# A change to a kernel

A Trainium2 kernel in raw Bass. Each change is traced through the code before it is run; then its result is given, and at the end why.

## The inputs

From the reference program:

~~~python
D_MODEL = 2048
BATCH = 1
SEQ = 256
DEPTH = 2
N_A_LAYERS = max(DEPTH // 2, 1)
N_B_LAYERS = DEPTH - N_A_LAYERS
SSM_EXPAND = 2
D_INNER = SSM_EXPAND * D_MODEL
SSM_HEAD_DIM = 64
SSM_HEADS = D_INNER // SSM_HEAD_DIM
SSM_GROUPS = 8
D_STATE = 128
D_CONV = 4
CHUNK = 128
GN = SSM_GROUPS * D_STATE
CONV_DIM = D_INNER + 2 * GN
D_IN_PROJ = D_INNER + CONV_DIM + SSM_HEADS
ATT_HEAD_DIM = 64
ATT_HEADS = D_MODEL // ATT_HEAD_DIM
KV_HEADS = 4
Q_PER_KV = ATT_HEADS // KV_HEADS
Q_WIDTH = ATT_HEADS * ATT_HEAD_DIM
KV_WIDTH = KV_HEADS * ATT_HEAD_DIM
WINDOW = 128
ROT_DIM = ATT_HEAD_DIM // 4
ROPE_THETA = 500000.0
ALPHA = (2.0 * DEPTH) ** 0.25
BETA = (8.0 * DEPTH) ** -0.25
EPS = 1e-5
DEPTH_2 = 1
N_MIXERS = 2
GRID_W = 64
NA_HEADS = 16
NA_HEAD_DIM = D_MODEL // NA_HEADS
WIN_H = 8
WIN_W = 16
ML_PROJ_FACTOR = 2
ML_INNER = ML_PROJ_FACTOR * D_MODEL
ML_HEADS = 4
ML_HEAD_DIM = ML_INNER // ML_HEADS
ML_QKV_BLOCK = 4
ML_CONV_K = 4
ML_CHUNK = 64
MLP_HIDDEN = 4 * D_MODEL
def setup_inputs(seed=0):
    out = dict(first_inputs(seed))
    for name, value in second_inputs(seed + 1).items():
        if name != "x":
            out[name + "_2"] = value
    return out
def setup_inputs(seed=0):
    import zlib
    import numpy as np
    out = dict(_drawn_inputs(seed))
    spreads = {}
    factors = {'a_conv_b': 5.252,
     'a_norm_w': 7.383,
     'kv_b': 8.0,
     'b_q_bias': 8.0,
     'b_sinks': 8.0,
     'norm_mix_2': 7.775,
     'norm_mlp_2': 9.415,
     'na_q_gain_2': 8.0,
     'na_k_gain_2': 8.0,
     'na_rel_bias_2': 2.903}
    for name, (base, spread) in spreads.items():
        noise = np.random.default_rng([zlib.crc32(name.encode()), seed]).standard_normal(out[name].shape)
        drawn = base * np.exp(spread * noise) if base else spread * noise
        out[name] = __import__('jax').numpy.asarray(drawn.astype(out[name].dtype))
    for name, factor in factors.items():
        out[name] = (out[name] * factor).astype(out[name].dtype)
    return out
~~~

## The kernel

This version passes the check below. Parts that the changes do not touch are left out, as marked.

~~~python
import numpy as np
import concourse.bass as bass
from concourse import mybir
from concourse.alu_op_type import AluOpType as ALU
from contextlib import ExitStack
F32 = mybir.dt.float32
F32R = mybir.dt.float32r
I32 = mybir.dt.int32
ACT = mybir.ActivationFunctionType
AX = mybir.AxisListType
P = 128
T = 256
D = 2048
# ... lines 14 to 18 left out
SPAN = 40
# ... lines 20 to 28 left out
def constants():
# ... lines 30 to 32 left out
    before = np.where(i[None, :] <= i[:, None], 0.0, NEG)
# ... lines 34 to 38 left out
    c[:, 640:768] = np.where(i[None, :] > i[:, None], 0.0, NEG)
# ... lines 40 to 42 left out
NH, NL = 5, 8
PAUSES = {("ao", 0, 12): 1, ("ao", 0, 14): 1}
class Unit:
    def __init__(self, stage, n, src, first, nk, feat=False, apart=None):
        self.stage, self.n, self.src, self.first, self.nk, self.feat, self.apart = stage, n, src, first, nk, feat, apart
        self.rows = 4 if feat else 2
        self.tiles = nk // self.rows
def plan():
    units, slots = [], []
    def unit(*args, **kw):
        units.append(Unit(*args, **kw))
        return [(len(units) - 1, j) for j in range(units[-1].tiles)]
    def held_back(a, b, *others):
        for part in (a[:-2], b[:-2], a[-2:], b[-2:], *others):
            slots.extend(part)
# ... lines 58 to 60 left out
    def features(stage, n, src):
        return unit(stage, n, src, 4 * n, 16, feat=True)
# ... lines 63 to 65 left out
    held_back(*[unit("ao", n, "w_ao", 16 * n, 32, apart="end" if n == 3 else None) for n in range(4)])
    slots.extend(unit("kv", 0, "w_kv", 0, 16, apart="start"))
    for n in range(4):
        slots.extend(unit("q", n, "w_bi", 8 * n, 16))
    for n in range(8):
        slots.extend(features("gate", n, "w_gate"))
    held_back(*[unit("bo", n, "w_bo", 8 * n, 16, apart="end" if n == 3 else None) for n in range(4)])
    for n in range(3):
        slots.extend(unit("v2", n, "w_qkv", 8 * n, 16, apart=None if n else "start"))
    for n in range(4):
        slots.extend(unit("k2", n, "w_qkv", 32 + 16 * n, 16))
        slots.extend(unit("q2", n, "w_qkv", 40 + 16 * n, 16))
    slots.extend(unit("v2", 3, "w_qkv", 24, 16))
    held_back(*[unit("o", n, "w_o", 8 * n, 16) for n in range(4)])
    for half in range(2):
        for n in range(8):
            slots.extend(unit("w1", 8 * half + n, "w_1", 8 * (8 * half + n), 16))
        held_back(*[unit("w2", 4 * half + n, "w_2", 64 * half + 16 * n, 32, apart="end" if half and n == 3 else None) for n in range(4)])
    visits = []
    i = 0
    while i < len(slots):
        u, j = slots[i]
        n = units[u].tiles
        for _ in range(PAUSES.get((units[u].stage, units[u].n, j), 0)):
            visits.append((i, None, []))
        def some(t, parts, *of):
            return [(i + m, 2 * (j + m) + h, t, p) for m in of for h in range(2) for p in parts]
        if units[u].feat:
            if i == 0:
                products = [(i, h, b, p) for h in range(4) for p in range(3) for b in range(2)]
            else:
                products = [(i, 4 * j + h, b, p) for p in ((3, 2) if j % 2 == 0 or i < 8 else (2, 3)) for h in range(4) for b in range(2)]
            visits.append((i, None, products))
        elif units[u].apart == "start" and j == 0:
            third = some(0, [1], 2)
            visits.append((i, i + 3, some(0, [0], 0, 1) + some(0, [1], 0, 1) + some(0, [2], 0, 1)))
            lows = some(0, [2], 2, 3)
            visits.append((i, i + 3, some(0, [0], 2) + third[:1] + some(0, [0], 3) + lows[:1]))
            visits.append((i, i + 3, lows[1:] + third[1:]))
            visits.append((i, i + 4, some(1, [0], 0) + some(1, [1], 0) + some(1, [2], 0)))
            visits.append((i, i + 4, some(1, [0], 1) + some(1, [1], 1) + some(0, [1], 3) + some(1, [2], 1)))
            visits.append((i + 1, i + 5, some(1, [0], 2, 3) + some(1, [1], 2, 3)))
            visits.append((i + 2, i + 6, some(1, [2], 2, 3)))
            i += 3
# ... lines 110 to 116 stand in the diff
        else:
            visits.append((i, None, [(i, k, t, p) for k in (2 * j, 2 * j + 1) for t in range(2) for p in range(3)]))
        i += 1
    return units, slots, visits
def marks(units, slots, visits):
    last = {}
    for v, (_, _, products) in enumerate(visits):
        for m, (i, k, t, p) in enumerate(products):
# ... lines 125 to 140 stand in the diff
    sync, high, low = out[0]
    for z in (sync, high, low):
        z.extend([("x", 0, 1), ("w", 0, 0), ("x", 1, 3), ("w", 0, 1)])
    on = {"fetched": 1, "high": 1, "low": 1}
    def advance(orders, done, reach, limit=None):
        sync, high, low = orders
        while on["low"] < min(on["high"], limit or n):
            low.append(("w", on["low"], None))
            on["low"] += 1
        while on["fetched"] < min(n, reach):
            i = on["fetched"]
            if i in (2, 4, 6):
                for z in orders:
                    z.append(("x", 2 * i, 4))
            sync.append(("w", i, None))
            on["fetched"] += 1
            if i < done + NH:
                high.append(("w", i, None))
                on["high"] += 1
        while on["high"] < min(on["fetched"], done + NH):
            high.append(("w", on["high"], None))
            on["high"] += 1
    for i in range(1, 4):
        advance(out[0], 0, i + 1)
    done = 0
    for orders, (i, limit, _) in zip(out, visits):
        done = min(i, done + 2)
# ... lines 168 to 174 stand in the diff
ORDER = [(g, n) for g in range(GROUPS) for n in ("B", "C", "x0", "x1", "x2", "x3", "z0", "z1", "z2", "z3")]
def ended(stage, n, half=1):
    return AT[INDEX[stage, n], half]
def scan_at(g):
    return ended("in", ORDER.index((g, "x3")) // 2) + (8 if g else 11)
def quad_at(Q):
    return ended("q", 0) + 6 + 5 * Q
def turned_tiles():
    return [((0, 1), (0,)), ((2, 3), (0,)), ((4, 5, 6, 7), (0,)), ((0, 1), (1,)), ((2, 3), (1,)), ((4, 5), (1,)), ((6, 7), (1,)),
            ((8, 9), (0, 1)), ((10, 11), (0, 1)), ((12, 13), (0, 1)), ((14, 15), (0, 1))]
TURNED = turned_tiles()
TURNED_AT = {(k, t): n + 1 for n, (ks, ts) in enumerate(TURNED) for k in ks for t in ts}
SEMS = ("act", "dve",
        "second", "high", "low", "aside", "weights", "x_high", "x_low",
        "par", "cst", "wd", "wd_high", "wd_low", "cwb",
        "ones", "dt_raw", "dt_in", "dt_e", "dt_al", "dt", "dt_t", "dt_tok", "da", "cum_ps", "cum_sb", "decs", "cum_out", "cum_in",
        "part", "sum", "ev", "conv", "tanh", "made", "cb_ps", "cb", "x_turned", "x_stored", "x_loaded", "xc", "dec", "mm", "y_ps", "ysum", "gated", "sq", "ssum", "ms", "rr", "rr_ps", "yn",
        "y_high", "y_low",
        "xres", "x1_out", "x1_in", "gb", "kvb", "res", "centred", "ln_ps", "ln_ev", "ln_high", "ln_low", "affine", "cols", "pos", "rope",
        "kv", "krows", "kt_ps", "kt", "qb0", "qb1", "qadd", "roped", "qt_ps", "qt", "sc_ps", "sm", "es", "e_es", "ex", "pn", "p_turned", "p_stored0", "p_stored1", "p_loaded0", "p_loaded1", "o_ps", "ot",
        "gpart", "gsum", "g_tanh", "g_z", "g_high", "g_low",
        "squares", "r1", "r2", "v2", "zeros", "bias0", "bias1", "hsq", "hr", "hn", "kq_ps", "kq_t", "k_turned", "k_stored", "k_loaded", "s2_ps", "s2", "nm2", "ex2", "pn2", "p2_ps", "p2", "edges", "o2_ps",
        "o_high", "o_low", "x3r", "x3_ps", "x3_high", "x3_low",
        "relu", "h_turned", "h_stored", "h_loaded", "h_high", "h_low", "w2r", "out")
class Waits:
    def __init__(self, eng, own=None):
        self.eng, self.mine, self.seen, self.told = eng, own, {}, 0
    def wait_ge(self, sem, n):
        if self.seen.get(sem.name, 0) < n:
            self.eng.wait_ge(sem, n)
            self.seen[sem.name] = n
# ... lines 206 to 209 left out
class Side:
    def __init__(self):
        self.work = []
    def at(self, visit, steps):
        self.work.append([visit, steps])
# ... lines 215 to 225 left out
def build(nc, a):
    ctx = ExitStack()
    with ctx:
        S = {name: ctx.enter_context(nc.semaphore("s_" + name)) for name in SEMS}
# ... lines 230 to 234 left out
        class Region:
            def __init__(self, at, n):
                self.at, self.end = at, at + n
            def __call__(self, name, shape, dt=F32):
# ... lines 239 to 241 left out
                assert self.at <= self.end, (name, self.at, self.end)
                return t
        ps = ctx.enter_context(nc.psum_tensor("ps", [P, 8, 512], F32))
        ring = Region(0, 4096 * (NH + NL))
        whi = ring("whi", [P, NH, 1024], F32R)
# ... lines 247 to 249 left out
        XT, YT = ring.end, ring.end + 32768
        KEEP = YT + 65536
        RES = KEEP + 6400
# ... lines 253 to 261 left out
        res = Region(RES, 16384)("res", [P, 2, D])
# ... lines 263 to 361 left out
        r2 = small[:, 130:132]
# ... lines 363 to 367 left out
        def banks(u):
            return (0, 1) if u % 2 == 0 else (2, 3)
        def main_and_rest(u):
            b = banks(u)[0]
# ... lines 372 to 390 left out
        def halves(i):
            return [slice(0, 512), slice(512, 1024)] if i == 0 else [slice(0, 1024)]
# ... lines 393 to 404 left out
        def quad_spans():
            return (0, slice(0, P)), (1, slice(P, 384))
# ... lines 407 to 416 left out
        def sync_program(eng):
            w = Waits(eng)
            side = Side()
            def fetch(kind, i, n):
                if kind == "x":
                    k = slice(i, i + n)
                    eng.dma_start(xraw[:, k, :], a["xt"][:, k, :]).then_inc(s_x[chunk(i)], 16)
                    return
                c = halves(i)[n or 0]
                if i >= NL:
                    w.wait_ge(S["weights"], USED[i - NL])
                u, j = SLOTS[i]
                eng.dma_start(raw[:, i % NL, c], a[UNITS[u].src][UNITS[u].first + j, :, c]).then_inc(S["second"] if n else s_raw[i % NL], 16)
            def store(n, t):
                c = slice(512 * n, 512 * n + 512)
# ... lines 432 to 437 stand in the diff
                eng.dma_start(p_way[n, :, :], p_squares[pr][:, :]).then_inc(S[f"p_stored{pr}"], 16)
                yield 2
                w.wait_ge(S[f"p_stored{pr}"], 16 * (Q + 1))
                w.wait_ge(S["o_ps"], 2 * (Q - 1) + pr + 1)
                blocks = p_way[n, :, :].rearrange("(i b) (c x) -> c b i x", i=4, c=4)
                for c in range(4):
                    eng.dma_start(pts[pr][32 * c:32 * c + 32, :, :, :, :].rearrange("p i m k a -> p i (m k a)"), blocks[c]).then_inc(S[f"p_loaded{pr}"], 16)
                yield
            def turned_keys(n):
                w.wait_ge(S["k_turned"], n + 1)
                eng.dma_start(k_way[n, :, :], k_squares[:, :]).then_inc(S["k_stored"], 16)
# ... lines 449 to 454 left out
                yield
            def turned_hidden(U):
                w.wait_ge(S["h_turned"], U + 1)
                eng.dma_start(h_way[U, :, :], h_squares[:, :]).then_inc(S["h_stored"], 16)
                yield 3
                w.wait_ge(S["h_stored"], 16 * (U + 1))
                w.wait_ge(S["h_low"], U)
                blocks = h_way[U, :, :].rearrange("(i a) (c x) -> c a i x", i=4, c=4)
                for c in range(4):
                    eng.dma_start(h_rows[32 * c:32 * c + 32, :, :], blocks[c]).then_inc(S["h_loaded"], 16)
                yield
# ... lines 466 to 477 stand in the diff
                if v == 4:
                    eng.dma_start(par[:, :], a["par"]).then_inc(S["par"], 16)
                    eng.dma_start(cst[:, :], a["cst"]).then_inc(S["cst"], 16)
# ... lines 481 to 487 stand in the diff
                i = ASIDE[layer]
                w.wait_ge(S["high"], high_at(i))
                eng.tensor_tensor(wlo[:, i % NL, 0:512], raw[:, i % NL, 0:512], whi[:, i % NH, 0:512].bitcast(F32), ALU.subtract).then_inc(S["aside"], 1)
                for n in range(3):
                    at = 11 * layer + n
                    ks, _ = TURNED[n]
                    o = slice(ks[0], ks[-1] + 1), slice(0, P)
                    w.wait_ge(S["ln_high"], at + 1)
                    eng.tensor_tensor(xlo[:, o[0], o[1]], lnt[:, at % 4, 0:P * len(ks)].rearrange("p (k t) -> p k t", k=len(ks)),
                                      xhi[:, o[0], o[1]].bitcast(F32), ALU.subtract).then_inc(S["ln_low"], 1)
            eng.memset(ones[:, :], 1.0).then_inc(S["ones"], 1)
# ... lines 499 to 514 left out
            eng.dma_start(res[:, :, :], a["x"]).then_inc(S["xres"], 16)
# ... lines 516 to 526 left out
            for n in range(4):
                c = slice(512 * n, 512 * n + 512)
                for row in range(2):
                    eng.dma_start(x1_way[:, c].rearrange("(c t r) d -> r c t d", t=2, r=2)[row], res[64 * row:64 * row + 64, :, c]).then_inc(S["x1_out"], 16)
                w.wait_ge(S["x1_out"], 32 * (n + 1))
                eng.dma_start(res[:, :, c], x1_way[:, c].rearrange("(t p) d -> p t d", t=2)).then_inc(S["x1_in"], 16)
# ... lines 533 to 543 left out
        def scalar_program(eng):
# ... lines 545 to 551 left out
            def high(kind, i, n):
                if kind == "x":
                    k = slice(i, i + n)
# ... lines 555 to 559 left out
                if i >= NH:
                    w.wait_ge(S["weights"], USED[i - NH])
                copy(whi[:, i % NH, c], raw[:, i % NL, c]).then_inc(S["high"], 1)
# ... lines 563 to 573 left out
            def copy_others(u, out, columns=False):
                w.wait_ge(S["weights"], END[u, 0])
                w.wait_ge(S["weights"], END[u, 1])
# ... lines 577 to 580 left out
            def in_proj(n):
# ... lines 582 to 584 left out
                copy_others(INDEX["in", n], sums[:, n % 2, :, :]).then_inc(S["part"], 1)
# ... lines 586 to 633 left out
            def turned(layer, n):
# ... lines 635 to 637 left out
                buf, bank = lnt[:, at % 4, :], ps[:, 4 + at % 4, :]
# ... lines 639 to 644 left out
                for j, k in enumerate(ks):
                    scale, shift = (R("g0", k), R("b0", k)) if layer == 0 else (gm[:, k:k + 1], bm[:, k:k + 1])
                    last = act(ACT.Identity, buf[:, j * width:j * width + width], bank[:, j * width:j * width + width], scale=scale, bias=shift)
                last.then_inc(S["ln_ev"], 1)
# ... lines 649 to 651 left out
            def square(c):
                for t in range(2):
                    m = 2 * c + t
                    w.wait_ge(S["squares"], m)
                    act(ACT.Square, junk[:, :], res[:, t, 512 * (c % 4):512 * (c % 4) + 512], accum_out=sqs[:, t, c % 4:c % 4 + 1]).then_inc(S["squares"], 1)
# ... lines 657 to 671 left out
            def keys():
                yield 7
                for half in range(2):
                    w.wait_ge(S["kt_ps"], half + 1)
                    copy(kt[:, 2 * half:2 * half + 2, :], ps[:, 4 + half, :].rearrange("p (h t) -> p h t", h=2)).then_inc(S["kt"], 1)
                    yield
            def queries(g):
                w.wait_ge(S["sc_ps"], 8 * g)
                for half in range(2):
                    w.wait_ge(S["qt_ps"], 2 * g + half + 1)
                    copy(qT[:, 2 * half:2 * half + 2, :], ps[:, 4 + half, :].rearrange("p (j t) -> p j t", j=2), scale=0.125).then_inc(S["qt"], 1)
# ... lines 683 to 697 left out
            def gates(n):
# ... lines 699 to 701 left out
                copy_others(INDEX["gate", n], gate[:, n % 2, 0, :].rearrange("p (k t) -> p k t", k=2), columns=True).then_inc(S["gpart"], 1)
# ... lines 703 to 709 left out
            def values(n):
                u = INDEX["v2", n]
                w.wait_ge(S["r1"], 1)
                for t in range(2):
                    w.wait_ge(S["weights"], END[u, t])
                    act(ACT.Identity, v2[:, t, 512 * n:512 * n + 512], ps[:, banks(u)[t], :], scale=r1[:, t:t + 1]).then_inc(S["v2"], 1)
                yield
            def head_norm(m):
                u = INDEX[("k2", "q2")[m % 2], m // 2]
                yield
                w.wait_ge(S["squares"], 8)
                for t in range(2):
                    for h in range(4):
                        c = 4 * t + h
                        w.wait_ge(S["weights"], END[u, t])
                        w.wait_ge(S["hsq"], 8 * m + c)
                        act(ACT.Square, junk[:, 0:P], ps[:, banks(u)[t], h * P:h * P + P], accum_out=hs[:, c:c + 1]).then_inc(S["hsq"], 1)
# ... lines 727 to 732 left out
                for t in range(2):
                    for h in range(4):
                        c = 4 * t + h
                        act(ACT.Identity, kq[:, m % 2, t, h * P:h * P + P], ps[:, banks(u)[t], h * P:h * P + P], scale=hr[:, c:c + 1]).then_inc(S["hn"], 1)
                    yield 1 if t == 0 else 6 if m % 2 == 0 else 3
                w.wait_ge(S["s2_ps"], 4 * (m // 2))
                for half in range(2):
                    if m % 2 == 0:
                        w.wait_ge(S["r1"], 3)
                        w.wait_ge(S["k_loaded"], 64 * (m // 2 + 1))
                        act(ACT.Identity, kT2[:, :, half * P:half * P + P].rearrange("p h (i a) -> p h i a", i=4), k_rows[:, :, half, :, :].rearrange("p i h a -> p h i a"), scale=gqk).then_inc(S["kq_t"], 1)
                    else:
                        w.wait_ge(S["kq_ps"], m + half)
                        o = ps[:, 4 + half, :]
                        copy(qT2[:, 2 * half:2 * half + 2, :], o.rearrange("p (j t) -> p j t", j=2)).then_inc(S["kq_t"], 1)
            def near(n):
# ... lines 749 to 766 left out
                def part(m):
                    k = 4 * n + m
                    w.wait_ge(S["o2_ps"], 4 * n + m + 2)
                    both, hi, _ = parts_of_o(k)
# ... lines 771 to 776 left out
                part(0)
                yield
                part(2)
            def into_x(n):
                yield 3
                for half in range(2):
                    w.wait_ge(S["x3_ps"], 2 * n + half + 1)
                    for i in range(2):
                        k = 4 * n + 2 * half + i
                        act(ACT.Identity, xhi[:, k, :], ps[:, 4 + (2 * n + half) % 4, i * T:i * T + T], scale=R("mlp", k)).then_inc(S["x3_high"], 1)
# ... lines 787 to 790 left out
            def hidden(U):
                u = INDEX["w1", U]
                yield
                w.wait_ge(S["h_turned"], U)
                for t in range(2):
                    w.wait_ge(S["weights"], END[u, t])
                    act(ACT.Relu, rl[:, t, :], ps[:, banks(u)[t], :]).then_inc(S["relu"], 1)
                yield 9
                if U >= 8:
                    w.wait_ge(S["weights"], END[INDEX["w2", 3], 1])
# ... lines 801 to 832 left out
            side.rest(len(VISITS) - 1)
        def vector_program(eng):
# ... lines 835 to 843 left out
            def stt(out, x, s, op, y, op2):
                return eng.scalar_tensor_tensor(out, x, s, y, op, op2)
            def low(kind, i, n):
                if kind == "x":
                    k = slice(i, i + n)
# ... lines 849 to 851 left out
                c = slice(512, 1024) if i in ASIDE else halves(i)[n or 0]
                w.wait_ge(S["high"], high_at(i, n))
                tt(ALU.subtract, wlo[:, i % NL, c], raw[:, i % NL, c], whi[:, i % NH, c].bitcast(F32)).then_inc(S["low"], 1)
# ... lines 855 to 860 left out
            def better(out, t1, t2, q):
# ... lines 862 to 866 left out
                return stt(out, t1, 1.5, ALU.add, out, ALU.mult)
            def time_steps():
# ... lines 869 to 892 left out
                for n in range(7, 0, -1):
                    w.wait_ge(mine, q)
                    q = own(stt(p, p, 1.0 / (2 * n + 1), ALU.add, s2, ALU.mult))
# ... lines 896 to 898 left out
                q = own(stt(p, p, 1.0, ALU.add, s, ALU.mult))
                w.wait_ge(mine, q)
                stt(dt, p, 2.0, ALU.mult, mx, ALU.add).then_inc(S["dt"], 1)
# ... lines 902 to 916 left out
            def rope_tables():
# ... lines 918 to 936 left out
                for bits in (9, 21, 33):
                    cs.append(float(np.round(two_pi * 2.0 ** bits) / 2.0 ** bits))
                    two_pi -= cs[-1]
                cs.append(float(np.float32(two_pi)))
                x = ang
                for part, c in ((kh, cs[0]), (kh, cs[1]), (kl, cs[0]), (kh, cs[2]), (kl, cs[1]), (kl, cs[2]), (kh, cs[3])):
                    w.wait_ge(mine, q)
                    q = own(stt(r, part, -c, ALU.mult, x, ALU.add))
# ... lines 945 to 951 left out
                for n in range(1, 17):
                    fact.append(fact[-1] * n)
# ... lines 954 to 956 left out
                for n in (13, 11, 9, 7, 5, 3):
                    w.wait_ge(mine, qs)
                    qs = own(stt(sn, sn, (-1.0) ** ((n - 1) // 2) / fact[n], ALU.add, h2, ALU.mult))
                    w.wait_ge(mine, qc)
                    qc = own(stt(cn, cn, (-1.0) ** ((n + 1) // 2) / fact[n + 1], ALU.add, h2, ALU.mult))
                yield
                w.wait_ge(mine, qs)
                qs = own(stt(sn, sn, 1.0, ALU.add, r, ALU.mult))
                w.wait_ge(mine, qc)
                qc = own(stt(cn, cn, -0.5, ALU.add, h2, ALU.mult))
# ... lines 967 to 969 left out
                q = own(stt(sin.rearrange("p t f -> p (t f)"), sn, 2.0, ALU.mult, cn, ALU.mult))
# ... lines 971 to 991 left out
            def in_proj(n):
                yield 2 if n else 1
                w.wait_ge(S["part"], n + 1)
                add_parts(INDEX["in", n], sums[:, n % 2, :, :]).then_inc(S["sum"], 1)
                yield 2 if n else 3
                last = {}
                for s in (1, 2, 3):
                    for b in convs[n]:
                        t, _ = taps(*blocks_of[n][b])
# ... lines 1001 to 1003 left out
                        w.wait_ge(mine, last.get(b, 0))
                        i = stt(z[:, s:T], sums[:, n % 2, b, 0:T - s], t[3 - s], ALU.mult, z[:, s:T], ALU.add)
                        if s == 3:
                            i.then_inc(S["conv"], 1)
                        else:
                            last[b] = own(i)
# ... lines 1010 to 1012 left out
                for b, x in enumerate(blocks_of[n]):
# ... lines 1014 to 1016 left out
                    stt(z, th[:, b, :], 1.0, ALU.add, z, ALU.mult).then_inc(S["made"], 1)
            def scan(g):
# ... lines 1019 to 1028 left out
                for h in range(8):
                    if h in (4, 5):
# ... lines 1031 to 1034 left out
                        for half in range(2):
                            z = x_rows[:, t, :].rearrange("p (i j b) -> p i j b", i=4, j=4)[:, 2 * half:2 * half + 2, :, :]
                            out = xc[:, t, :].rearrange("p (j half i b) -> p half i j b", j=4, half=2, i=2)[:, half, :, :, :]
                            steps = dt_tok[:, t, 8 * g:8 * g + 8].rearrange("p (j half) -> p half j", half=2)[:, half, :]
# ... lines 1039 to 1047 left out
                for j in range(4):
                    stt(y2[:, j, :], X[:, j, :], R("d", 4 * g + j), ALU.mult, ps[:, 4 + j // 2, (j % 2) * T:(j % 2) * T + T], ALU.add).then_inc(S["ysum"], 1)
# ... lines 1050 to 1074 left out
                for j in range(4):
                    w.wait_ge(S["rr_ps"], g + 1)
                    w.wait_ge(S["gated"], 4 * g + j + 1)
                    stt(y2[:, j, :], y2[:, j, :], R("norm_w", 4 * g + j), ALU.mult, ps[:, 7, 0:T], ALU.mult).then_inc(S["yn"], 1)
# ... lines 1079 to 1087 left out
            def residual(layer, n, t):
                c = slice(512 * n, 512 * n + 512)
                u = INDEX[("ao", "bo")[layer], n]
# ... lines 1091 to 1094 left out
                w.wait_ge(S["weights"], END[u, t])
                stt(res[:, t, c], res[:, t, c], ALPHA, ALU.mult, ps[:, banks(u)[t], :], ALU.add).then_inc(S["res"], 1)
                w.wait_ge(S["res"], 8 * layer + 2 * n + t + 1)
                return own(eng.bn_stats(stats[:, t, n, :], res[:, t, c]))
# ... lines 1099 to 1114 left out
            def centre(c, t, q):
                r = slice(512 * c, 512 * c + 512)
                w.wait_ge(mine, q)
                ts2(res[:, t, r], res[:, t, r], mv[:, t, 0:1], ALU.subtract, rs[t], ALU.mult).then_inc(S["centred"], 1)
            def ln_low(layer, n):
                at = 11 * layer + n
                ks, tiles = TURNED[n]
                o = slice(ks[0], ks[-1] + 1), slice(tiles[0] * P, tiles[-1] * P + P)
# ... lines 1123 to 1131 left out
            def layer_norm(layer):
# ... lines 1133 to 1154 left out
                for c in range(4):
                    r = slice(512 * c, 512 * c + 512)
# ... lines 1157 to 1159 left out
                    for t in range(2):
                        w.wait_ge(S["centred"], 8 * layer + 8)
                        qs.append(own(tt(ALU.mult, res[:, t, r], res[:, t, r], lngb[:, 0, r])))
                    for t in range(2):
                        w.wait_ge(mine, qs[t])
                        tt(ALU.add, res[:, t, r], res[:, t, r], lngb[:, 1, r]).then_inc(S["affine"], 1)
                    yield
            def mean_square(part):
                w.wait_ge(S["squares"], part)
# ... lines 1169 to 1171 left out
            def scale_of_x2():
# ... lines 1173 to 1177 left out
                stt(r1m, r1, 1.0 / P, ALU.mult, r1, ALU.mult).then_inc(S["r1"], 1)
                stt(gqk, R("qg"), 128.0 ** -0.5, ALU.mult, R("kg"), ALU.mult).then_inc(S["r1"], 1)
                yield
            def scale_of_x3():
                yield 2
                q = guess(r2, rms, rt1, rt2, mean_square(16))
                yield
                q = own(better(r2, rt1, rt2, q))
                yield
                q = own(better(r2, rt1, rt2, q))
                q = own(better(r2, rt1, rt2, q))
                w.wait_ge(mine, q)
                tt(ALU.mult, r2, r2, r2).then_inc(S["r2"], 1)
            def keys():
                u = INDEX["kv", 0]
# ... lines 1193 to 1195 left out
                for t in range(2):
                    b = banks(u)[t]
                    w.wait_ge(S["weights"], END[u, t])
# ... lines 1199 to 1205 left out
            def queries(g):
                u = INDEX["q", g]
# ... lines 1208 to 1210 left out
                for t in range(2):
                    w.wait_ge(S["weights"], END[u, t])
                    tt(ALU.add, qt[:, t, :], ps[:, banks(u)[t], :], qb[:, g % 2, :]).then_inc(S["qadd"], 1)
# ... lines 1214 to 1216 left out
            def quad(Q):
# ... lines 1218 to 1239 left out
                for pr in range(2):
                    c = slice(2 * pr, 2 * pr + 2)
# ... lines 1242 to 1257 left out
            def gates(n):
# ... lines 1259 to 1261 left out
                add_parts(INDEX["gate", n], gz.rearrange("p (k t) -> p k t", k=2), columns=True).then_inc(S["gsum"], 1)
# ... lines 1263 to 1265 left out
                q = own(stt(gz, gate[:, n % 2, 1, :], 1.0, ALU.add, gz, ALU.mult))
                w.wait_ge(mine, q)
                w.wait_ge(S["ot"], n + 1)
                stt(gz, gz, 0.5, ALU.mult, ot[:, k:k + 2, :].rearrange("p k t -> p (k t)"), ALU.mult).then_inc(S["g_z"], 1)
# ... lines 1270 to 1341 left out
            def into_x(n):
                u = INDEX["o", n]
                c = slice(512 * n, 512 * n + 512)
                yield
                for t in range(2):
                    w.wait_ge(S["affine"], 8 + 2 * n + t + 1)
                    w.wait_ge(S["squares"], 2 * n + t + 1)
                    w.wait_ge(S["weights"], END[u, t])
                    tt(ALU.add, res[:, t, c], res[:, t, c], ps[:, banks(u)[t], :]).then_inc(S["x3r"], 1)
                yield 2
                for half in range(2):
                    for i in range(2):
                        k = 4 * n + 2 * half + i
                        w.wait_ge(S["x3_high"], 4 * n + 2 * half + 2)
                        stt(xlo[:, k, :], ps[:, 4 + (2 * n + half) % 4, i * T:i * T + T], R("mlp", k), ALU.mult,
# ... lines 1357 to 1370 left out
                   hidden_columns(hhi, U).bitcast(F32)).then_inc(S["h_low"], 1)
            def out_of(n, *tiles):
                u = INDEX["w2", n]
                c = slice(512 * (n % 4), 512 * (n % 4) + 512)
                if n < 7:
                    yield
                for t in tiles:
                    w.wait_ge(S["r2"], 1)
                    w.wait_ge(S["x3_ps"], 2 * (n % 4) + 2)
                    w.wait_ge(S["w2r"], 2 * (n - 4) + t + 1)
                    w.wait_ge(S["x3r"], 2 * (n % 4) + t + 1)
                    w.wait_ge(S["squares"], 8 + 2 * (n % 4) + t + 1)
# ... lines 1383 to 1388 stand in the diff
            for n in range(40):
                side.at(ended("in", n), in_proj(n))
            for g in range(GROUPS):
                side.at(scan_at(g), scan(g))
            for layer, stage in enumerate(("ao", "bo")):
                for n in range(3):
                    side.at(ended(stage, n), add_done(layer, n))
                side.at(ended(stage, 3, 0), layer_norm_first(layer))
                side.at(ended(stage, 3), layer_norm(layer))
            side.at(ended("kv", 0), keys())
            for g in range(4):
                side.at(ended("q", g), queries(g))
# ... lines 1401 to 1406 left out
            for n in range(4):
                side.at(ended("k2", n), head_norm(2 * n))
                side.at(ended("k2", n) + 7, turned_keys(n))
                side.at(ended("q2", n), head_norm(2 * n + 1))
                side.at(ended("q2", n), near(n))
            for n in range(4):
                side.at(ended("o", n), into_x(n))
            side.at(ended("w1", 6), scale_of_x3())
            for U in range(16):
                side.at(ended("w1", U), hidden(U))
            for n in range(8):
# ... lines 1418 to 1425 stand in the diff
                if v == 8:
                    w.wait_ge(S["par"], 16)
                    ts(cwb[:, :], par[:, 0:240], 0.5, ALU.mult).then_inc(S["cwb"], 1)
                side.turn(v)
            side.rest(len(VISITS) - 1)
        def tensor_program(eng):
            w = Waits(eng)
            side = Side()
            def mul(out, x, y, start=True, stop=True):
                return eng.matmul(out, x, y, start=start, stop=stop, skip_group_check=True)
            def flip(out, x):
                return eng.transpose(out, x, ident if x.shape[0] == P else cst[0:x.shape[0], 0:x.shape[0]])
            def wait_for_banks(u):
                if u < 2:
                    return
                x = UNITS[u - 2]
                n = x.n
                if x.stage == "in":
                    w.wait_ge(S["sum"], n + 1)
                elif x.stage in ("ao", "bo"):
                    w.wait_ge(S["res"], 8 * (x.stage == "bo") + 2 * n + 2)
                elif x.stage == "kv":
                    w.wait_ge(S["kv"], 4)
                elif x.stage == "q":
                    w.wait_ge(S["qadd"], 2 * n + 2)
                elif x.stage == "gate":
                    w.wait_ge(S["gsum"], n + 1)
                elif x.stage == "v2":
                    w.wait_ge(S["v2"], 2 * n + 2)
                elif x.stage in ("k2", "q2"):
                    w.wait_ge(S["hn"], 16 * n + 8 + 8 * (x.stage == "q2"))
                elif x.stage == "o":
                    w.wait_ge(S["x3r"], 2 * n + 2)
                elif x.stage == "w1":
                    w.wait_ge(S["relu"], 2 * n + 2)
                else:
                    w.wait_ge(S["w2r"], 2 * n + 2)
            def factor(x, k, tiles, part):
                high = part == 0
                if x.stage == "in":
                    w.wait_ge(S["x_high" if high else "x_low"], chunk(k) + 1)
                    return (xhi, xlo)[part]
                if x.stage == "ao":
                    w.wait_ge(S["y_high" if high else "y_low"], k + 1)
                    return (yhi, ylo)[part]
                if x.stage in ("kv", "q", "gate", "v2", "k2", "q2"):
                    at = max(TURNED_AT[k, t] for t in tiles)
                    w.wait_ge(S["ln_high" if high else "ln_low"], at + (11 if x.stage in ("v2", "k2", "q2") else 0))
                    return (xhi, xlo)[part]
                if x.stage == "bo":
                    w.wait_ge(S["g_high" if high else "g_low"], k // 2 + 1)
                    return (ghi, glo)[part]
                if x.stage == "o":
                    w.wait_ge(S["o_high" if high else "o_low"], k // 2 + 1)
                    return (ohi, olo)[part]
                if x.stage == "w1":
                    w.wait_ge(S["x3_high" if high else "x3_low"], k + 1)
                    return (xhi, xlo)[part]
                w.wait_ge(S["h_high" if high else "h_low"], 8 * (x.n // 4) + k // 4 + 1)
                return (hhi, hlo)[part]
            def weight(i, k, part):
                rows = UNITS[SLOTS[i][0]].rows
                c = slice(k % rows * (1024 // rows), (k % rows + 1) * (1024 // rows))
                if part == 0:
                    w.wait_ge(S["high"], high_at(i, c.start // 512))
                elif i in ASIDE and c.start == 0:
                    w.wait_ge(S["aside"], ASIDE.index(i) + 1)
                else:
                    w.wait_ge(S["low"], high_at(i, c.start // 512))
                return whi[:, i % NH, c] if part == 0 else wlo[:, i % NL, c]
            opened = set()
            def product(v, m, i, k, x, p):
                u = SLOTS[i][0]
                unit = UNITS[u]
# ... lines 1500 to 1506 stand in the diff
                    if p == 3:
                        factor(unit, k, (0, 1), 0)
                        factor(unit, k, (0, 1), 1)
                        q = mul(bank, left, xhl[:, k, :, :].rearrange("p s t -> p (s t)"), start=k == 0, stop=False)
                    else:
# ... lines 1512 to 1520 stand in the diff
            def time_steps():
                w.wait_ge(S["wd_low"], 1)
                w.wait_ge(S["x_low"], 5)
                for k in range(16):
                    mul(ps[:, 7, 0:T], wdhl[:, k, :, :].rearrange("p s h -> p (s h)"), xhi[:, k, :], start=k == 0, stop=False)
                    q = mul(ps[0:64, 7, 0:T], wdhl[:, k, 0, :], xlo[:, k, :], start=False, stop=k == 15)
                q.then_inc(S["dt_in"], 1)
                yield 8
                dt = d64[7]
                w.wait_ge(S["cst"], 16)
                w.wait_ge(S["dt_raw"], 2)
# ... lines 1532 to 1539 left out
                for t in range(2):
                    mul(ps[0:64, 7, t * P:t * P + P], da_tok[:, t, :], tri)
                    mul(ps[:, 7, T + t * 64:T + t * 64 + 64], tri, da_tok[:, t, :])
                mul(ps[:, 7, T + 128:T + 192], ones[:, :], da_tok[:, 0, :]).then_inc(S["cum_ps"], 1)
            def scan(g):
# ... lines 1545 to 1547 left out
                mul(ps[:, 4, 0:T], Bm[:, 0:P], Cm)
                mul(ps[:, 4, T:384], Bm[:, P:T], Cm[:, P:T]).then_inc(S["cb_ps"], 1)
                yield 12
                for j in range(4):
# ... lines 1552 to 1557 left out
                    for i in range(2):
                        h = 2 * j + i
                        w.wait_ge(S["mm"], 8 * g + h + 1)
                        mul(ps[64 * i:64 * i + 64, 4 + j // 2, c:c + T], xc[:, 0, 64 * h:64 * h + 64], cum[:, h, 0:T], stop=False)
                    for i in range(2):
                        h = 2 * j + i
                        q = mul(ps[64 * i:64 * i + 64, 4 + j // 2, c + P:c + T], xc[:, 1, 64 * h:64 * h + 64], cum[:, h, T:384], start=False)
# ... lines 1565 to 1569 left out
                for t in range(2):
                    q = mul(ps[:, 7, T + t:T + t + 1], ssum[:, t * P:t * P + P], ones[:, 0:1])
# ... lines 1572 to 1578 left out
            def turned(layer, n):
# ... lines 1580 to 1585 left out
                for j, k in enumerate(ks):
                    for t in tiles:
                        c = j * width + (t - tiles[0]) * P
                        q = flip(ps[:, 4 + at % 4, c:c + P], res[:, t, k * P:k * P + P])
# ... lines 1590 to 1599 left out
            def keys():
# ... lines 1601 to 1603 left out
                for half in range(2):
                    for i in range(2):
                        for t in range(2):
                            q = flip(ps[:, 4 + half, i * T + t * P:i * T + t * P + P], krows[:, t, 2 * half + i, :])
                    q.then_inc(S["kt_ps"], 1)
                    yield
            def queries(g):
# ... lines 1611 to 1616 left out
                for half in range(2):
                    for j in range(2):
                        for t in range(2):
                            q = flip(ps[:, 4 + half, j * T + t * P:j * T + t * P + P], qt[:, t, (2 * half + j) * P:(2 * half + j) * P + P])
                    q.then_inc(S["qt_ps"], 1)
                yield
            def quad(Q):
# ... lines 1624 to 1630 left out
                for pr in range(2):
                    h = 2 * (Q % 2) + pr
                    for t, n in ((0, P), (1, T)):
                        for i in range(2):
                            r = slice(64 * i, 64 * i + 64)
                            q = mul(ps[:, quad_bank(2 * pr + i), t * P:t * P + n], qT[r, h, t * P:t * P + P], kt[r, g, 0:n])
# ... lines 1637 to 1642 left out
                for pr in range(2):
                    w.wait_ge(S[f"p_loaded{pr}"], 64 * (Q + 1))
                    for i in range(2):
                        o = ps[64 * i:64 * i + 64, 4, pr * T:pr * T + T]
                        mul(o, vt[:, 0, g * 64:g * 64 + 64], queries_of_keys(pr, i, 0, 1), stop=False)
                        q = mul(o[:, P:T], vt[:, 1, g * 64:g * 64 + 64], queries_of_keys(pr, i, 2), start=False)
                    q.then_inc(S["o_ps"], 1)
            def head_norm(n):
# ... lines 1651 to 1653 left out
                for half in range(2):
                    for j in range(2):
                        for t in range(2):
                            q = flip(ps[:, 4 + half, j * T + t * P:j * T + t * P + P], kq[:, 1, t, (2 * half + j) * P:(2 * half + j) * P + P])
                    q.then_inc(S["kq_ps"], 1)
            def near(n):
                yield 10
                for h in range(4):
# ... lines 1662 to 1664 left out
                    for t in range(2):
                        q = mul(ps[:, 4 + h, t * KEYS:t * KEYS + KEYS], qT2[:, h, t * P:t * P + P], kT2[:, h, t * (T - KEYS):t * (T - KEYS) + KEYS])
# ... lines 1667 to 1680 left out
                for pr in range(2):
# ... lines 1682 to 1684 left out
                    for m in (2 * pr, 2 * pr + 1):
# ... lines 1686 to 1688 left out
                        mul(o[:, 0:KEYS], v2[:, 0, H * P:H * P + P], pt2[:, m, 0:KEYS], stop=False)
                        q = mul(o[:, T - KEYS:T], v2[:, 1, H * P:H * P + P], pt2[:, m, KEYS:2 * KEYS], start=False)
                        q.then_inc(S["o2_ps"], 1)
                    yield
            def into_x(n):
                yield 3
                w.wait_ge(S["x3r"], 2 * n + 2)
                for half in range(2):
                    w.wait_ge(S["x3_low"], 2 * (2 * n + half) - 6)
                    for i in range(2):
                        k = 4 * n + 2 * half + i
                        for t in range(2):
                            q = flip(ps[:, 4 + (2 * n + half) % 4, i * T + t * P:i * T + t * P + P], res[:, t, k * P:k * P + P])
# ... lines 1702 to 1717 left out
            for v, (_, _, products) in enumerate(VISITS):
                for m, (i, k, x, p) in enumerate(products):
                    product(v, m, i, k, x, p)
                side.turn(v)
            side.rest(len(VISITS) - 1)
        block = ctx.enter_context(nc.Block())
        @block.sync
        def _(eng):
            sync_program(eng)
        @block.scalar
        def _(eng):
            scalar_program(eng)
        @block.vector
        def _(eng):
            vector_program(eng)
        @block.gpsimd
        def _(eng):
            gpsimd_program(eng)
        @block.tensor
        def _(eng):
# ... lines 1738 to 1800 left out
def neighbours(rel):
    col = np.arange(64)
    start = np.clip(col - 8, 0, 48)
    half, c, row, key_c, key_row = np.meshgrid(np.arange(2), np.arange(32), np.arange(4), np.arange(SPAN), np.arange(4), indexing="ij")
    c, key_c = c + 32 * half, key_c + 24 * half
# ... lines 1806 to 1820 left out
~~~

## The check

Each version is built for the chip and then run in the instruction-level simulator with its race detector on. The run must end, and the outputs must be finite and agree with the reference within bounds. A version can fail by a data race, a semaphore race, a deadlock, NaN or inf, wrong values, a read of memory that it has not written, or a refusal by the build. The simulator fills memory that was never written with NaN and refuses most reads of bytes that still belong to an earlier tile. The race detector takes semaphore waits and drains, with what follows from them, as order. Queue order serves between TensorE's matmuls and transposes, except in the row-tile case below; on another engine it does not order a compute instruction's write after an earlier compute instruction's read, whatever the distance. It also counts as data races, when nothing orders them, two engines on one PSUM bank and 32-partition quadrant, reads included; two matmuls from different row tiles of one tiling mode into one bank and quadrant; and two Pool instructions in which different Q7 cores both read or both write the same 16 partitions, the cores being counted from each operand's start partition. A wait on an engine's compute instruction covers its earlier compute instructions. Most reads of SBUF or PSUM bytes last written under another tensor's name are refused, padding included.

## Change 1, to the kernel above

~~~diff
--- before.py
+++ after.py
@@ -110,7 +110,9 @@
         elif units[u].apart == "end" and j == n - NH:
             for t in range(2):
                 for m in range(NH):
-                    visits.append((i + m * t, i + NH + 1 + (t and m > NH - 3), some(t, range(3), m)))
+                    split = t and m == NH - 1 and units[u].stage == "w2"
+                    products = [(a, k, t, 10 + 3 * half + p) for half in range(2) for a, k, _, p in some(t, range(3), m)] if split else some(t, range(3), m)
+                    visits.append((i + m * t, i + NH + 1 + (t and m > NH - 3), products))
             i += NH - 1
         elif j == n - 1:
             visits.append((i, None, some(0, range(3), 0) + some(1, range(3), 0)))
@@ -125,16 +127,20 @@
             u = slots[i][0]
             last["used", i] = v, m
             last["end", u, t] = v, m
+            if 10 <= p < 13:
+                last["half"] = v, m
     used, end, count, where = {}, {}, {}, {}
     for n, at in enumerate(sorted(set(last.values()))):
         count[at] = n + 1
     for key, at in last.items():
-        if key[0] == "used":
+        if key == "half":
+            half = count[at]
+        elif key[0] == "used":
             used[key[1]] = count[at]
         else:
             end[key[1:]] = count[at]
             where[key[1:]] = at[0]
-    return count, used, end, where
+    return count, used, end, where, half
 def feed(slots, visits):
     n = len(slots)
     out = [([], [], []) for _ in visits]
@@ -168,7 +174,7 @@
         advance(orders, done, done + (NL if i > 3 else 5), limit)
     return out
 UNITS, SLOTS, VISITS = plan()
-MARK, USED, END, AT = marks(UNITS, SLOTS, VISITS)
+MARK, USED, END, AT, HALF = marks(UNITS, SLOTS, VISITS)
 FEED = feed(SLOTS, VISITS)
 INDEX = {(x.stage, x.n): u for u, x in enumerate(UNITS)}
 ASIDE = [SLOTS.index((INDEX[stage, 0], 2)) for stage in ("kv", "v2")]
@@ -432,6 +438,12 @@
                 w.wait_ge(S["w2r"], 2 * (4 + n) + t + 1)
                 eng.dma_start(a["out"][0, :, c].rearrange("(r c) d -> c r d", r=4)[32 * t:32 * t + 32], res[:, t, c]).then_inc(S["out"], 16)
                 yield
+            def store_last():
+                for half in range(2):
+                    c = slice(1536 + 256 * half, 1792 + 256 * half)
+                    w.wait_ge(S["w2r"], 16 + half)
+                    eng.dma_start(a["out"][0, :, c].rearrange("(r c) d -> c r d", r=4)[32:64], res[:, 1, c]).then_inc(S["out"], 16)
+                yield
             def turned_weights(Q, pr):
                 n = 2 * Q + pr
                 w.wait_ge(S["p_turned"], n + 1)
@@ -466,12 +478,13 @@
             for U in range(16):
                 side.at(ended("w1", U) + 4, turned_hidden(U))
             for n in range(4):
-                for t in range(2):
+                for t in range(2 if n < 3 else 1):
                     side.at(ended("w2", 4 + n, t) + (n < 3), store(n, t))
                 side.at(ended("k2", n) + 8, turned_keys(n))
             for Q in range(8):
                 for pr in range(2):
                     side.at(quad_at(Q) + 6 + 2 * pr, turned_weights(Q, pr))
+            side.at(ended("w2", 7, 1), store_last())
             for v, orders in enumerate(FEED):
                 for order in orders[0]:
                     fetch(*order)
@@ -481,7 +494,7 @@
                     eng.dma_start(wd[:, :, :], a["w_dt"]).then_inc(S["wd"], 16)
                 side.turn(v)
             side.rest(len(VISITS) - 1)
-            w.wait_ge(S["out"], 8 * 16)
+            w.wait_ge(S["out"], 9 * 16)
         def gpsimd_program(eng):
             w = Waits(eng)
             def lows_aside(layer):
@@ -1383,6 +1396,13 @@
                     w.wait_ge(S["weights"], END[u, t])
                     stt(res[:, t, c], ps[:, banks(u)[t], :], r2[:, t:t + 1], ALU.mult, res[:, t, c], ALU.add).then_inc(S["w2r"], 1)
                 yield
+            def out_last():
+                w.wait_ge(S["weights"], HALF)
+                stt(res[:, 1, 1536:2048], ps[:, banks(INDEX["w2", 7])[1], :], r2[:, 1:2], ALU.mult, res[:, 1, 1536:2048], ALU.add).then_inc(S["w2r"], 1)
+                w.wait_ge(S["w2r"], 16)
+                w.wait_ge(S["weights"], END[INDEX["w2", 7], 1])
+                stt(res[:, 1, 1792:2048], ps[:, 4, 0:256], r2[:, 1:2], ALU.mult, res[:, 1, 1792:2048], ALU.add).then_inc(S["w2r"], 1)
+                yield
             scaled = {}
             side.at(9, time_steps())
             side.at(19, rope_tables())
@@ -1418,8 +1438,8 @@
                 if n < 7:
                     side.at(ended("w2", n), out_of(n, 0, 1))
                 else:
-                    for t in range(2):
-                        side.at(ended("w2", n, t), out_of(n, t))
+                    side.at(ended("w2", n, 0), out_of(n, 0))
+                    side.at(ended("w2", n, 1), out_last())
             for v, orders in enumerate(FEED):
                 for order in orders[2]:
                     low(*order)
@@ -1500,7 +1520,7 @@
                 if u not in opened:
                     wait_for_banks(u)
                     opened.add(u)
-                last = k == unit.nk - 1 and p == (3 if unit.feat and i >= 8 else 2)
+                last = k == unit.nk - 1 and p == (3 if unit.feat and i >= 8 else 2 if p < 10 else 15 if p > 12 else 12)
                 if unit.feat:
                     left = weight(i, k, p == 2)[:, x * P:x * P + P]
                     bank = ps[:, banks(u)[x], :]
@@ -1512,9 +1532,12 @@
                         right = factor(unit, k, (0, 1), p == 1)[:, k, :]
                         q = mul(bank[:, 0:T] if p == 0 else bank[:, T:2 * T], left, right, start=k == 0 and p == 0, stop=last)
                 else:
-                    left = factor(unit, k, (x,), p == 2)
-                    right = weight(i, k, p == 1)
-                    q = mul(ps[:, banks(u)[x], :], left[:, k, x * P:x * P + P], right, start=(u, x) not in opened, stop=last)
+                    part = p if p < 10 else (p - 10) % 3
+                    c = slice(0, 512) if p < 10 else slice(0, 256) if p < 13 else slice(256, 512)
+                    left = factor(unit, k, (x,), part == 2)
+                    right = weight(i, k, part == 1)
+                    bank = ps[:, 4, 0:256] if p > 12 else ps[:, banks(u)[x], c]
+                    q = mul(bank, left[:, k, x * P:x * P + P], right[:, c], start=(u, x) not in opened or p == 13 and k == unit.nk - 2, stop=last)
                     opened.add((u, x))
                 if (v, m) in MARK:
                     q.then_inc(S["weights"], 1)
~~~

### Trace

1. The hunks, in order.
- plan: the last visit (t=1, m=NH-1) of an apart="end" unit of stage "w2" gets products with p = 10+3*half+p, twice as many.
- marks: a new mark `last["half"]` on the last product with 10 <= p < 13; HALF is returned; `weights` gets one more increment.
- sync: `store_last`, two DMAs of 256 columns of res[:,1], waiting on `w2r` 16 and 17; store(3,1) is dropped; the final wait on `out` becomes 9*16.
- vector: `out_last` replaces out_of(7,1); two stt, reading the unit's bank for t=1 and ps[:,4,0:256].
- tensor: `last`, column slices c, the bank choice and `start` for p >= 10.

2. Which visit is split? Only `apart="end" if half and n == 3` has stage w2, so it is unit ("w2", 7), nk=32, tiles=16. The branch starts at j=11. With m=4, `some` gives slot i+4, k = 2*(11+4)+h = 30, 31, p=0..2. The new order is k=30 p=10,11,12; k=31 p=10,11,12; k=30 p=13,14,15; k=31 p=13,14,15. The ao and bo end units have split False and keep their products.

3. Marks. `last["half"]` lands on m=5 (k=31, p=12). `used` of that slot and `end` (u,1) both land on m=11. The key "half" is tested before `key[0] == "used"`, so it never reaches the else branch. Counts come from the sorted positions: HALF = END[u,1] - 1, all earlier counts unchanged. `if (v, m) in MARK: q.then_inc(S["weights"], 1)` increments at m=5 and m=11, which matches both counts.

4. Products of half 0. Let B = banks(u)[1], which is 1 or 3. For p=10..12, part = 0,1,2, c = 0:256, and the output is ps[:, B, 0:256] with `start` False, since (u,1) is already in `opened` and p != 13. These add onto the sums for k=0..29, giving the full sum over k=0..31 in columns 0:256. Columns 256:512 of B keep the partial sum over k=0..29. `weight` returns a 512-wide slice (rows=2), so right[:, 0:256] is in range.

5. Products of half 1. For p=13..15 the output is ps[:, 4, 0:256] and right[:, 256:512]. `p == 13 and k == unit.nk - 2` sets start at k=30, the first of these, and clears bank 4 only. The Trainium skill, PSUM — Partial Sum Buffer, states that first_mm clears the bits of the one 2 KiB bank that holds the output, so B is untouched. Bank 4 ends with the sum over k=30,31 for output columns 1792:2048. `last` is True at k=31 for p=12 and p=15.

6. Is bank 4 free when p=13 starts? The last printed users of bank 4 are into_x: TensorE flips, ScalarE reads (`x3_high`) and VectorE reads (`x3_low`). The w1 products wait in `factor` on `x3_high` and `x3_low` up to k+1 = 16, so TensorE has waited for all those reads long before w2. The hidden path goes through h_turned and DMA in the printed lines; part of it is left out. No printed access to bank 4 competes.

7. First stt of out_last. It waits `weights` >= HALF, the increment on m=5, and reads the whole of ps[:, B, :]. All writes to B are at or before m=5, and a wait on an engine's compute instruction covers its earlier compute instructions. After m=5 TensorE writes only bank 4, so the read of B meets no TensorE access on that bank. It computes res[:,1,1536:2048] += r2 * B over 512 columns: complete for 1536:1792, partial (k=0..29) for 1792:2048. Shapes are 512 on all three operands, with one PSUM input.

8. Waits that left with out_of(7,1): `r2` 1, `x3_ps` 8, `w2r` 2*3+1+1 = 8, `x3r` 8, `squares` 16, and possibly lines that the diff context does not print. out_of(7,0) runs first on the same engine and waits `r2` 1, `x3_ps` 8, `w2r` 7, `x3r` 7, `squares` 15. Is the t=1 version of each covered?
- `squares` 16: scale_of_x3 calls mean_square(16), which does `w.wait_ge(S["squares"], part)` on VectorE at ended("w1",6), earlier in the stream.
- `x3r` 8: TensorE's into_x(3) waits `x3r` 2*3+2 = 8 before its flips, and `x3_ps` 8 follows from them.
- `w2r` 8: this is the write of res[:,1,1536:2048] by out_of(3,1), on VectorE itself, where queue order does not serve. wait_for_banks for unit ("w2", 5) has x = ("w2", 3), since consecutive indices: the w1 units of half 1 lie between w2 3 and w2 4, so that pairing needs correcting.

9. Correction. The unit order is w2 0..3, then w1 8..15, then w2 4..7. Unit ("w1", 9) has u-2 = ("w2", 3), and its wait_for_banks takes the else branch: `w.wait_ge(S["w2r"], 2 * n + 2)` = 8. TensorE waits there before all products of w2 7, so the wait on HALF carries the order to out_last. Further, unit ("w2", 7) waits `w2r` 2*5+2 = 12 itself. The read-modify-write of res in the first stt is ordered after out_of(3,1).

10. `w2r` counts. out_of(0..6) gives 14, out_of(7,0) gives 15, provided the side steps run in that order. out_of(6) has a leading yield at ended("w2",6); unit 6 ends before the last five slots of unit 7 (held_back puts c and d whole, in order), and out_of(7,0) sits five visits later, so 13 and 14 come first. The first stt of out_last gives 16 and the second 17. All increments come from VectorE in order. `w.wait_ge(S["w2r"], 16)` orders the second stt after the first, and the wait on END[u,1] orders it after the bank 4 products. It adds r2 * (k=30,31) to columns 1792:2048, which completes the sum arithmetically.

11. store_last, half 0. It waits `w2r` >= 16 and reads res[:,1,1536:1792]. Writer 16 has finished. The second stt touches only 1792:2048, disjoint from this read, so the DMA and the stt can overlap without sharing bytes.

12. store_last, half 1. It waits `w2r` >= 17 and reads res[:,1,1792:2048], after both writers. The destination rows [32:64] equal 32*t:32*t+32 for t=1, the columns are disjoint from half 0, and the rows from store(3,0), which writes rows 0:32.

13. `out` count: stores for n=0..2 give 6, store(3,0) gives 1, store_last gives 2, so 9 DMAs and 144 = 9*16. Only the full total is waited for.

14. Deadlock? store_last sits at the last visit, after all fetches that visit needs in program order (`fetch` precedes `side.turn(v)`). out_last waits only on TensorE marks, and these products need `high`, `low` and `h_*` values already required before. How Side orders steps is left out.

15. Weighing. The first stt reading all 512 columns of B looks like a slip, but the partial sum for 1792:2048 lives there and the remainder in bank 4, so the wide read is what makes the values right. No printed line gives a race, a miscount or a wrong sum. The riskiest new access is the read of B while TensorE still runs; it is closed by `bank = ps[:, 4, 0:256] if p > 12` together with the wait on HALF. The forecast is a pass.

Verdict before the run: it passes the check (chance of passing: 88 in 100).

### Result

The version passed the check. It also gave the right result on a Trainium2 chip.

## Why change 1 passed

A near version failed with a data race:

~~~text
PsumBankConflict: PSUM bank conflict (core 0): DVE READ(ps) and the earlier PE WRITE(ps) both use PSUM bank 1, partitions 0-31, and nothing orders them: the earlier instruction is PE instruction #9934 and engine DVE is only synchronized with PE instructions through #9928.
Prior Instruction I-22345 :  PE Matmult out=[dt.float32@ps_set+768:[[4096, 128], [1, 256]]] in=[dt.float32r@whi_49_set+1792:[[5120, 128], [1, 256]], dt.float32r@hlo_128_set+8064:[[8192, 128], [1, 128]]] start_tensor_calc=False stop_tensor_calc=True tile_size=(128, 128) tile_position=(0, 0)  update:S[s_weights]++1
[cut]
~~~

From that version to this one:

~~~diff
--- before.py
+++ after.py
@@ -1398,10 +1398,9 @@
                 yield
             def out_last():
-                b = ps[:, banks(INDEX["w2", 7])[1], :]
-                for half in range(2):
-                    c = slice(256 * half, 256 * half + 256)
-                    x = res[:, 1, 1536 + 256 * half:1792 + 256 * half]
-                    w.wait_ge(S["weights"], END[INDEX["w2", 7], 1] if half else HALF)
-                    stt(x, b[:, c], r2[:, 1:2], ALU.mult, x, ALU.add).then_inc(S["w2r"], 1)
+                w.wait_ge(S["weights"], HALF)
+                stt(res[:, 1, 1536:2048], ps[:, banks(INDEX["w2", 7])[1], :], r2[:, 1:2], ALU.mult, res[:, 1, 1536:2048], ALU.add).then_inc(S["w2r"], 1)
+                w.wait_ge(S["w2r"], 16)
+                w.wait_ge(S["weights"], END[INDEX["w2", 7], 1])
+                stt(res[:, 1, 1792:2048], ps[:, 4, 0:256], r2[:, 1:2], ALU.mult, res[:, 1, 1792:2048], ALU.add).then_inc(S["w2r"], 1)
                 yield
             scaled = {}
@@ -1538,5 +1537,6 @@
                     left = factor(unit, k, (x,), part == 2)
                     right = weight(i, k, part == 1)
-                    q = mul(ps[:, banks(u)[x], c], left[:, k, x * P:x * P + P], right[:, c], start=(u, x) not in opened, stop=last)
+                    bank = ps[:, 4, 0:256] if p > 12 else ps[:, banks(u)[x], c]
+                    q = mul(bank, left[:, k, x * P:x * P + P], right[:, c], start=(u, x) not in opened or p == 13 and k == unit.nk - 2, stop=last)
                     opened.add((u, x))
                 if (v, m) in MARK:
~~~

The easiest place to break is the first `stt` of `out_last`. It reads bank 1 after only `w.wait_ge(S["weights"], HALF)`, while TensorE still has the six products with p = 13 to 15 to run. The rule comes from the check and from the Trainium skill, PSUM — Partial Sum Buffer: two engines must not be on one bank and quadrant unordered, even at disjoint columns. The message agrees with it.

The line that keeps this right is `bank = ps[:, 4, 0:256] if p > 12 else ps[:, banks(u)[x], c]`: after HALF, TensorE's products leave bank 1 alone.

The near version wrote them to `ps[:, banks(u)[x], c]`. Its message names a matmul at `ps_set+768`, which is 512 + 256: bank 1, columns 256:512, with `hlo` and the `s_weights` increment, so k = 31, p = 15. It is #9934, while DVE had waited through #9928, six products earlier, the HALF mark. The DVE read is `b[:, c]` for half 0, since half 1 waits for END, the mark on #9934 itself.

Moving the products splits the sum. Bank 1 keeps k = 0..29 for those columns, so the first `stt` adds all 512. Bank 4 opens with `p == 13 and k == unit.nk - 2`, and the second `stt` adds it after `w2r` 16 and END.

The trace in hindsight. Step 7 decided it: after HALF the products go to bank 4, so the read meets no write to its bank.

Step 8, "unit ("w2", 5) has x = ("w2", 3)", is false: its u-2 is ("w1", 15). Step 9 supplies the right carrier, ("w1", 9), which waits `w2r` 8.

Step 10, "out_of(7,0) sits five visits later", is false: it sits 11 + 5 = 16 visits after `ended("w2", 6)`. The order of increments stands.

Step 4 left the bank as 1 or 3; the message gives 1. Step 14, "out_last waits only on TensorE marks", is false: it also waits `w2r` 16, which its own first `stt` gives, so there is still no deadlock. Step 8 allowed for unprinted waits in `out_of`, but the waits of `out_of` are all printed. Steps 6, 10 and 14 rested on left-out lines (hidden path, `Side`). The pass settles these for the check: no conflict on bank 4, no missing wait, no deadlock.

To carry over. When an accumulation in PSUM is split so that one part is read early, check that every matmul after the early semaphore mark that does not wait for that read targets another bank (or quadrant), not only other columns. Then check that the new bank is opened with `start` and that both partial sums are added.
